# A change to a kernel

A Trainium2 kernel in Tile. Each change is traced through the code before it is run; then its result is given, and at the end why.

## The inputs

From the reference program:

~~~python
D_MODEL = 1024
BATCH = 1
SEQ = 2048
DEPTH = 1
CTX_LEN = 256
GRID_W = 64
W_CONV = D_MODEL
W_LRU = D_MODEL
LRU_BLOCKS = 8
LRU_BW = W_LRU // LRU_BLOCKS
CONV_A_WIDTH = 3
CONV_B_WIDTH = 4
LRU_C = 8.0
RMS_EPS = 1e-6
PROJ_WIDTHS = (W_CONV, W_CONV, W_CONV, W_CONV, W_LRU, W_LRU, D_MODEL, D_MODEL)
SPLIT_POINTS = tuple(int(v) for v in np.cumsum(PROJ_WIDTHS)[:-1])
D_IN = int(sum(PROJ_WIDTHS))
kernel_name = "hybrid_shortconv_rglru_dit_block"
_drawn_inputs = setup_inputs
def setup_inputs(seed: int = 0) -> dict:
    key = jax.random.key(seed)
    ks = jax.random.split(key, 20)
    f32 = jnp.float32
    nrm = lambda k, shape, s: jax.random.normal(k, shape, f32) * s
    x = nrm(ks[0], (BATCH, SEQ, D_MODEL), 1.0)
    c = nrm(ks[1], (BATCH, D_MODEL), 1.0)
    ctx = nrm(ks[2], (BATCH, CTX_LEN, D_MODEL), 1.0)
    c_ctx = nrm(ks[3], (D_MODEL,), 1.0)
    w_ada = nrm(ks[4], (DEPTH, D_MODEL, 3 * D_MODEL), D_MODEL ** -0.5)
    b_ada = nrm(ks[5], (DEPTH, 3 * D_MODEL), 0.02)
    norm_g = 1.0 + nrm(ks[6], (DEPTH, D_MODEL), 0.05)
    w_in = nrm(ks[7], (DEPTH, D_MODEL, D_IN), D_MODEL ** -0.5)
    conv3_w = nrm(ks[8], (DEPTH, CONV_A_WIDTH, W_CONV), CONV_A_WIDTH ** -0.5)
    conv4_w = nrm(ks[9], (DEPTH, CONV_B_WIDTH, W_LRU), CONV_B_WIDTH ** -0.5)
    conv4_b = nrm(ks[10], (DEPTH, W_LRU), 0.02)
    lru_wr = nrm(ks[11], (DEPTH, 2, LRU_BLOCKS, LRU_BW, LRU_BW), LRU_BW ** -0.5)
    lru_br = nrm(ks[12], (DEPTH, 2, W_LRU), 0.02)
    lru_wi = nrm(ks[13], (DEPTH, 2, LRU_BLOCKS, LRU_BW, LRU_BW), LRU_BW ** -0.5)
    lru_bi = nrm(ks[14], (DEPTH, 2, W_LRU), 0.02)
    a_pow = jax.random.uniform(ks[15], (DEPTH, 2, W_LRU), f32, 0.9, 0.999)
    base = a_pow ** (1.0 / LRU_C)
    lru_lambda = jnp.log(base) - jnp.log1p(-base)
    w_out_a = nrm(ks[16], (DEPTH, W_CONV, D_MODEL), W_CONV ** -0.5)
    w_out_b = nrm(ks[17], (DEPTH, W_LRU, D_MODEL), W_LRU ** -0.5)
    w_o = nrm(ks[18], (DEPTH, D_MODEL, D_MODEL), D_MODEL ** -0.5)
    final_g = 1.0 + nrm(ks[19], (D_MODEL,), 0.05)
    return {"x": x, "c": c, "ctx": ctx, "c_ctx": c_ctx, "w_ada": w_ada, "b_ada": b_ada,
            "norm_g": norm_g, "w_in": w_in, "conv3_w": conv3_w, "conv4_w": conv4_w,
            "conv4_b": conv4_b, "lru_wr": lru_wr, "lru_br": lru_br, "lru_wi": lru_wi,
            "lru_bi": lru_bi, "lru_lambda": lru_lambda, "w_out_a": w_out_a,
            "w_out_b": w_out_b, "w_o": w_o, "final_g": final_g}
def setup_inputs(seed=0):
    import zlib
    import numpy as np
    out = dict(_drawn_inputs(seed))
    spreads = {}
    factors = {'ctx': 10.762, 'lru_br': 26.868, 'lru_bi': 8.0}
    for name, (base, spread) in spreads.items():
        noise = np.random.default_rng([zlib.crc32(name.encode()), seed]).standard_normal(out[name].shape)
        drawn = base * np.exp(spread * noise) if base else spread * noise
        out[name] = __import__('jax').numpy.asarray(drawn.astype(out[name].dtype))
    for name, factor in factors.items():
        out[name] = (out[name] * factor).astype(out[name].dtype)
    return out
~~~

## The kernel

This version passes the check below.

~~~python
from contextlib import ExitStack
import concourse.bass as bass
import concourse.tile as tile
from concourse import mybir
from concourse._compat import with_exitstack
F32 = mybir.dt.float32
F32R = mybir.dt.float32r
AF = mybir.ActivationFunctionType
ALU = mybir.AluOpType
PSUM = bass.MemoryType.PSUM
P = 128
D = 1024
K = D // P
SEQ = 2048
CTX = 256
T = 512
NT = SEQ // T
ROW = 64
EPS = 1e-6
PARAMS = (("g", K), ("bada", 3 * K), ("w3", 3 * K), ("w4", 4 * K), ("b4", K), ("br", 2 * K),
          ("bi", 2 * K), ("lam", 2 * K), ("fg", K), ("c", K), ("cc", K))
NPAR = sum(n for _, n in PARAMS)
@with_exitstack
def trunk(ctx: ExitStack, tc: tile.TileContext, par, eye2, xT, ctxT, wada, wgate, crow, win, woa, wob, wo, lru, out):
    nc = tc.nc
    act, dve, pe = nc.scalar, nc.vector, nc.tensor
    A = act.activation
    def load(dst, src):
        nc.sync.dma_start(out=dst, in_=src)
    def stt(o, a, s, b, op0, op1, **kw):
        dve.scalar_tensor_tensor(o, a, s, b, op0=op0, op1=op1, **kw)
    M, AD, SU = ALU.mult, ALU.add, ALU.subtract
    ps = ctx.enter_context(tc.tile_pool(name="ps", bufs=6, space=PSUM))
    bd = ctx.enter_context(tc.tile_pool(name="bd", bufs=2, space=PSUM))
    cst = ctx.enter_context(tc.tile_pool(name="cst", bufs=1))
    big = ctx.enter_context(tc.tile_pool(name="big", bufs=4))
    wp = ctx.enter_context(tc.tile_pool(name="wp", bufs=2))
    def acc(name):
        return ps.tile([P, T], F32, tag="acc", name=name)
    h_dram = tc.dram_tile([2, P, K, T], F32, name="h_dram")
    pk_dram = tc.dram_tile([K, 2, P, 3, T], F32, name="pk_dram")
    yl_dram = tc.dram_tile([K, NT, P, T], F32, name="yl_dram")
    pa_dram = tc.dram_tile([K, NT, P, T], F32, name="pa_dram")
    ctx.enter_context(tc.manual_schedule())
    pr = cst.tile([P, NPAR], F32, name="pr")
    load(pr, par)
    eye = cst.tile([2, 2], F32, name="eye")
    load(eye, eye2)
    pv, o = {}, 0
    for nme, n in PARAMS:
        pv[nme] = pr[:, o:o + n]
        o += n
    def col(nme, j):
        return pv[nme][:, j:j + 1]
    ones = cst.tile([P, P], F32, name="ones")
    dve.memset(ones, 1.0)
    epsd = cst.tile([P, 1], F32, name="epsd")
    dve.memset(epsd, EPS)
    sc = cst.tile([P, K, 2], F32, name="sc")
    A(sc[:, :, 0], pv["c"], AF.Sigmoid)
    A(sc[:, :, 1], pv["cc"], AF.Sigmoid)
    dve.tensor_mul(sc[:, :, 0], sc[:, :, 0], pv["c"])
    dve.tensor_mul(sc[:, :, 1], sc[:, :, 1], pv["cc"])
    ns = cst.tile([P, 2 * K], F32, name="ns")
    hs = cst.tile([P, 2 * K], F32, name="hs")
    st = cst.tile([P, K, 2], F32, name="st")
    ab = cst.tile([P, 2, 2, K], F32, name="ab")
    gate = cst.tile([P, K], F32, name="gate")
    order = []
    for hf in range(2):
        for c in range(K):
            order += [win[4 * K + c], win[2 * K + c], win[c], win[K + c], win[3 * K + c]]
        order += [win[6 * K + d] for d in range(K)]
        order += [woa[d] for d in range(K)]
    for hf in range(2):
        order += [win[5 * K + c] for c in range(K)]
        order += [win[7 * K + d] for d in range(K)]
        order += [wob[d] for d in range(K)]
        order += [wo[d] for d in range(K)]
    raws, parts, special = {}, {}, {}
    def fetch(i):
        if i < len(order) and i not in raws:
            raws[i] = wp.tile([P, K, P], F32, tag="wr", name=f"wr{i}")
            load(raws[i], order[i])
    def split(i):
        if i >= len(order):
            return
        fetch(i)
        if i in special:
            hi, lo = special[i]()
        else:
            hi = wp.tile([P, K, P], F32R, tag="wh", name=f"wh{i}")
            lo = wp.tile([P, K, P], F32R, tag="wl", name=f"wl{i}")
        A(hi, raws[i], AF.Copy)
        dve.tensor_sub(lo, raws[i], hi)
        parts[i] = (hi, lo)
        fetch(i + 1)
    def gemm(dst, w, x, passes=(0, 1, 2), ks=range(K)):
        (wh, wl), (xh, xl) = w, x
        for j in passes:
            a, b = ((wh, xh), (wl, xh), (wh, xl))[j]
            for k in ks:
                pe.matmul(dst, a[:, k, :], b[:, k, :], start=j == 0 and k == 0, stop=j == 2 and k == K - 1)
    def unit(i, t, x, mid=None):
        a = acc(f"a{i}_{t}")
        if mid:
            gemm(a, parts[i], x[t], (0,))
            mid()
            gemm(a, parts[i], x[t], (1, 2))
        else:
            gemm(a, parts[i], x[t])
        return a
    def rsq(dst, ss, tmp):
        A(dst, ss, AF.Ln, bias=epsd, scale=1.0 / D)
        A(dst, dst, AF.Exp, scale=-0.5)
        stt(tmp, dst, -0.5 / D, dst, M, M)
        stt(tmp, ss, D * EPS, tmp, AD, M)
        stt(dst, tmp, 1.5, dst, AD, M)
    def bcast_sum(src):
        a = acc("ss")
        n = src.shape[-1]
        pe.matmul(a[:, :n], ones, src, start=True, stop=True)
        return a[:, :n]
    def pq(tag, name, dt=F32R):
        return big.tile([P, K, T], dt, tag=tag, name=name)
    def pair(tag, name):
        return [(pq(tag, f"{name}{t}h"), pq(tag, f"{name}{t}l")) for t in range(2)]
    lag = []
    def flush():
        while lag:
            lag.pop(0)()
    def put(dst, k, x):
        hi, lo = dst[0][:, k, :], dst[1][:, k, :]
        A(hi, x, AF.Copy)
        lag.append(lambda: dve.tensor_sub(lo, x, hi))
    def put_h(dst, k, x):
        hi, lo = dst[0][:, k, :], dst[1][:, k, :]
        b = ab[:, 0, 1, k:k + 1]
        A(hi, x, AF.Identity, bias=b)
        lag.append(lambda: stt(lo, x, b, hi, AD, SU))
    def mod(x, rs, k, v=0):
        stt(x, x, ab[:, v, 0, k:k + 1], rs, M, M)
    hT = pair("P", "hA")
    cxs = ExitStack()
    cx = cxs.enter_context(tc.tile_pool(name="cx", bufs=1))
    hc = cx.tile([P, K, CTX], F32, name="hc")
    xs = [pq("Q", f"xs{t}", F32) for t in range(2)]
    qt = pq("Q", "qt", F32)
    rss = [qt[:, 0, :], qt[:, 1, :], qt[:, 2, :CTX]]
    w23 = []
    def square(x, n, key, j):
        sq = qt[:, key:K:K - 1 - key, :n] if j == 0 else qt[:, 3 + 2 * (j % 2):5 + 2 * (j % 2), :n]
        A(sq, x[:, 2 * j:2 * j + 2, :], AF.Square)
        return sq
    def sums(x, n, key):
        s2 = square(x, n, key, 0)
        for j in range(1, K // 2):
            dve.tensor_add(s2, s2, square(x, n, key, j))
        dve.tensor_add(rss[key], rss[key], qt[:, K - 1, :n])
    def newton(key, n, b):
        tmp_, r = qt[:, K - 1, :n], rss[key]
        stt(tmp_, r, -0.5 / D, r, M, M)
        stt(tmp_, b, D * EPS, tmp_, AD, M)
        stt(r, tmp_, 1.5, r, AD, M)
    def hmod(t, *ks):
        for k in ks:
            mod(xs[t][:, k, :], rss[t], k)
    def hput(t, *ks):
        for k in ks:
            put_h(hT[t], k, xs[t][:, k, :])
    def los(n):
        for _ in range(n):
            lag.pop(0)()
    def rln(key, b):
        A(rss[key], b, AF.Ln, bias=epsd, scale=1.0 / D)
        A(rss[key], rss[key], AF.Exp, scale=-0.5)
    def hcmod(k):
        mod(hc[:, k, :], rss[2], k, 1)
        A(hc[:, k, :], hc[:, k, :], AF.Identity, bias=ab[:, 1, 1, k:k + 1])
    def wdest(j):
        def f():
            if not w23:
                w23.append(pq("Q", "w23"))
            return [w23[0][:, :, (2 * j + h) * P:(2 * j + h + 1) * P] for h in range(2)]
        return f
    def wdest4():
        w = pq("Q", "w4x")
        return w[:, :, 0:P], w[:, :, P:2 * P]
    special[2], special[3], special[4] = wdest(0), wdest(1), wdest4
    with tc.tile_pool(name="s0", bufs=1) as s0:
        wcs = {}
        def xload(t):
            for j in range(2):
                k = slice(j * K // 2, (j + 1) * K // 2)
                load(xs[t][:, k, :], xT[t, :, k, :])
        def wload(m, mid=None):
            wcs[m] = s0.tile([P, K, 4 * P], F32, tag="wc", name=f"wc{m}", bufs=2)
            for j in range(2):
                k = slice(j * K // 2, (j + 1) * K // 2)
                load(wcs[m][:, k, :], wada[m, :, k, :])
                if mid and j == 0:
                    xload(0)
        wload(0)
        wload(1, "x0")
        lam = pv["lam"]
        t0 = s0.tile([P, 2 * K], F32, name="t0")
        t1 = s0.tile([P, 2 * K], F32, name="t1")
        q = s0.tile([P, 2 * K], F32, name="q")
        stt(t0, lam, -1.0, lam, M, ALU.max)
        A(t0, t0, AF.Exp, scale=-1.0)
        dve.tensor_scalar(q, t0, 2.0, None, op0=AD)
        dve.reciprocal(q, q)
        dve.tensor_mul(q, q, t0)
        dve.tensor_mul(t0, q, q)
        dve.memset(t1, 1.0 / 19)
        for j in range(17, 0, -2):
            dve.tensor_mul(t1, t1, t0)
            dve.tensor_scalar(t1, t1, 1.0 / j, None, op0=AD)
        dve.tensor_mul(t1, t1, q)
        dve.tensor_scalar(q, lam, -1.0, 0.0, op0=M, op1=ALU.max)
        stt(t1, t1, 2.0, q, M, AD)
        dve.tensor_scalar(ns, t1, -8.0, None, op0=M)
        dve.tensor_scalar(hs, t1, 4.0, None, op0=M)
        rows = {}
        def matvec(m, ks=range(K)):
            if 0 in ks:
                rows[m] = acc(f"row{m}")[:2, :]
            for k in ks:
                pe.matmul(rows[m], sc[:, k, :], wcs[m][:, k, :], start=k == 0, stop=k == K - 1)
        def evac(m):
            r = rows[m]
            rows[m] = s0.tile([2, 4 * P], F32, tag="rows", name=f"rows{m}", bufs=2)
            A(rows[m], r, AF.Copy)
        def turn(m):
            mv = bd.tile([P, T], F32, tag="bd", name="mods")[:, :8].rearrange("p (a j v) -> p a j v", a=2, j=2)
            for a in range(2):
                for j in range(2):
                    q_ = (2 * a + j) * P
                    pe.matmul(mv[:, a, j, :], rows[m][:, q_:q_ + P], eye, start=True, stop=True)
            k = 2 * m
            for v in range(2):
                s_, b_ = ab[:, v, 0, k:k + 2], ab[:, v, 1, k:k + 2]
                dve.tensor_add(s_, mv[:, 0, :, v], pv["bada"][:, K + k:K + k + 2])
                dve.tensor_add(b_, mv[:, 1, :, v], pv["bada"][:, k:k + 2])
                stt(s_, s_, 1.0, pv["g"][:, k:k + 2], AD, M)
        matvec(0)
        wload(2)
        evac(0)
        sums(xs[0], T, 0)
        matvec(1, range(4))
        turn(0)
        matvec(1, range(4, 6))
        b0 = bcast_sum(rss[0])
        rln(0, b0)
        matvec(1, range(6, K))
        wload(3)
        fetch(0)
        fetch(1)
        load(hc, ctxT)
        xload(1)
        evac(1)
        newton(0, T, b0)
        matvec(2, range(5))
        turn(1)
        matvec(2, range(5, K))
        hmod(0, 0, 1)
        hput(0, 0, 1)
        hmod(0, 2, 3)
        evac(2)
        hput(0, 2, 3)
        los(4)
        matvec(3, range(4))
        turn(2)
        matvec(3, range(4, K))
        hmod(0, 4, 5)
        split(0)
        hput(0, 4, 5)
        los(2)
        split(1)
        evac(3)
        sums(hc, CTX, 2)
        aL, aG = acc("aL"), acc("aG")
        k6, k8 = range(6), range(6, K)
        def lg(p_, ks):
            for i, a in enumerate((aL, aG)):
                gemm(a, parts[i], hT[0], (p_,), ks)
        lg(0, k6)
        turn(3)
        hmod(0, 6, 7)
        hput(0, 6, 7)
        los(2)
    lg(1, k6)
    b2 = bcast_sum(rss[2])
    lg(0, k8)
    lg(1, k8)
    lg(2, range(K))
    for half in range(2):
        base = half * 7 * K
        ya = []
        with tc.tile_pool(name=f"lp{half}", bufs=1) as lp:
            def lt(tag, bufs=1, shape=(P, T), dt=F32):
                return lp.tile(list(shape), dt, tag=tag, name=tag, bufs=bufs)
            def scan(o, a, u, init):
                dve.tensor_tensor_scan(o, a, u, init, op0=M, op1=AD)
            wrs = {}
            def bd_fetch(c):
                if c < K:
                    wrs[c] = lt("br", 1, (P, 4, P))
                    load(wrs[c], lru[c])
            bd_fetch(0)
            late = []
            def step(c):
                S = {}
                i0 = base + 5 * c
                def bd_split():
                    S["bw"] = lt("bh", 1, (P, 4, P), F32R), lt("bl", 1, (P, 4, P), F32R)
                    A(S["bw"][0], wrs[c], AF.Copy)
                    dve.tensor_sub(S["bw"][1], wrs[c], S["bw"][0])
                    bd_fetch(c + 1)
                def conv4(a, xc, r):
                    A(xc, a, AF.Identity, scale=col("w4", 2 * K + c), bias=col("b4", c))
                    av = a.rearrange("p (g r) -> p g r", r=r)
                    xv = xc.rearrange("p (g r) -> p g r", r=r)
                    stt(xv[:, :, 2:], av[:, :, :r - 2], col("w4", c), xv[:, :, 2:], M, AD)
                    stt(xv[:, :, 1:], av[:, :, :r - 1], col("w4", K + c), xv[:, :, 1:], M, AD)
                    stt(xv[:, :, :r - 1], av[:, :, 1:], col("w4", 3 * K + c), xv[:, :, :r - 1], M, AD)
                def split_x(xc):
                    n = xc.shape[-1]
                    xh, xl = lt("xh", 1, dt=F32R)[:, :n], lt("xl", 1, dt=F32R)[:, :n]
                    A(xh, xc, AF.Copy)
                    dve.tensor_sub(xl, xc, xh)
                    S["x"] = (xh, xl)
                def alloc_gates(t, n=T):
                    pk = lt("pk", 2, (P, 3, T))
                    if n == T or c:
                        r = [lt(x) for x in ("rf", "if", "af", "rb")]
                    else:
                        r = [lt("sg", 2), lt("sg", 2), lt("af"), lt("cn", 2)]
                    S[t, 0] = [x[:, :n] for x in r[:3]]
                    S[t, 1] = [r[3][:, :n], pk[:, 1, :n], pk[:, 0, :n]]
                    S[t] = pk
                def bdmm(t, d, n=T):
                    (bh, bl), (xh, xl) = S["bw"], S["x"]
                    S["g"] = g = []
                    p_ = bd.tile([P, T], F32, tag="bd", name="bdp") if n < T else None
                    for j in range(2):
                        if n < T:
                            q_ = p_[:, j * n:(j + 1) * n]
                        else:
                            q_ = bd.tile([P, T], F32, tag="bd", name="bdp")
                        for m, (w, v) in enumerate(((bh, xh), (bl, xh), (bh, xl))):
                            pe.matmul(q_, w[:, 2 * d + j, :], v, start=m == 0, stop=m == 2)
                        g.append(q_)
                def sig(t, d):
                    for q_, dst, b in zip(S["g"], S[t, d], ("br", "bi")):
                        A(dst, q_, AF.Sigmoid, bias=col(b, d * K + c))
                def decay(t):
                    for d in range(2):
                        r, i, a = S[t, d]
                        A(a, r, AF.Exp, scale=ns[:, d * K + c:d * K + c + 1])
                        A(r, r, AF.Tanh, scale=hs[:, d * K + c:d * K + c + 1])
                    for d in range(2):
                        A(S[t, d][0], S[t, d][0], AF.Sqrt)
                def drive(t, xc, d):
                    r, i, a = S[t, d]
                    dve.tensor_mul(i, i, xc)
                    stt(r, a, 1.0, r, AD, M)
                    dve.tensor_mul(i, i, r)
                def cx_gemm(w=None):
                    a = acc("ac")[:, :CTX]
                    for k in range(K):
                        pe.matmul(a, (raws[i0] if w is None else w)[:, k, :], hc[:, k, :], start=k == 0, stop=k == K - 1)
                    S["xcc"] = lt("xc" if c else "gc", 2)[:, :CTX]
                    conv4(a, S["xcc"], CTX)
                    split_x(S["xcc"])
                def cx_bd():
                    alloc_gates("c", CTX)
                    for d in range(2):
                        bdmm("c", d, CTX)
                        sig("c", d)
                def cx_scan():
                    pk = S["c"]
                    drive("c", S["xcc"], 0)
                    r, i, a = S["c", 0]
                    scan(pk[:, 2, :CTX], a, i, 0.0)
                    dve.tensor_copy(st[:, c, 0:1], pk[:, 2, CTX - 1:CTX])
                    drive("c", S["xcc"], 1)
                    r, i, a = S["c", 1]
                    scan(i[:, ::-1], a[:, ::-1], i[:, ::-1], 0.0)
                    dve.tensor_copy(st[:, c, 1:2], i[:, 0:1])
                def conv_x(t, a):
                    S["xc", t] = lt("xc", 2)
                    conv4(a, S["xc", t], ROW)
                def gc(t, a):
                    S["gc", t] = lt("gc", 2)
                    A(S["gc", t], a, AF.Copy)
                def scans(t):
                    pk = S[t]
                    drive(t, S["xc", t], 0)
                    r, i, a = S[t, 0]
                    init = st[:, c, 0:1] if t == 0 else S[0][:, 2, T - 1:T]
                    scan(pk[:, 2, :], a, i, init)
                    drive(t, S["xc", t], 1)
                    if half == 0:
                        load(pk_dram[c, t], pk)
                    if t == 1:
                        dve.tensor_copy(st[:, c, 0:1], pk[:, 2, T - 1:T])
                        if half == 1:
                            for tt in (1, 0):
                                pk = S[tt]
                                init = st[:, c, 1:2] if tt else S[1][:, 1, 0:1]
                                scan(pk[:, 1, ::-1], pk[:, 0, ::-1], pk[:, 1, ::-1], init)
                                dve.tensor_add(pk[:, 2, :], pk[:, 2, :], pk[:, 1, :])
                                load(yl_dram[c, 2 + tt], pk[:, 2, :])
                            dve.tensor_copy(st[:, c, 1:2], S[0][:, 1, 0:1])
                def conv3(t, a):
                    cv = S["gc", t]
                    dve.tensor_mul(cv, a, cv)
                    y = S["y", t] = lt("cn", 2)
                    dve.tensor_scalar(y, cv, col("w3", K + c), None, op0=M)
                    cv_, yv = (z.rearrange("p (g r) -> p g r", r=ROW) for z in (cv, y))
                    stt(yv[:, :, 1:], cv_[:, :, :ROW - 1], col("w3", c), yv[:, :, 1:], M, AD)
                    stt(yv[:, :, :ROW - 1], cv_[:, :, 1:], col("w3", 2 * K + c), yv[:, :, :ROW - 1], M, AD)
                def gb(t, a):
                    dve.tensor_mul(S["y", t], S["y", t], a)
                def zs(t, a):
                    sg = S["sg", t] = lt("sg", 2)
                    A(sg, a, AF.Sigmoid)
                def zp(t, a):
                    sg = S["sg", t]
                    dve.tensor_mul(sg, sg, a)
                    dve.tensor_mul(S["y", t], S["y", t], sg)
                    flush()
                    if not ya:
                        ya.extend(pair("Q", f"ya{half}"))
                    put(ya[t], c, S["y", t])
                def za(t, a):
                    zs(t, a)
                    zp(t, a)
                if half == 0 and c == 0:
                    split(2)
                    w0 = lt("pk", 2, (P, 3, T))[:, :2, :].rearrange("p a (b n) -> p (a b) n", n=P)
                    load(w0, order[0])
                    sums(xs[1], T, 1)
                    split(3)
                    load(h_dram[0], xs[0])
                    conv_x(0, aL)
                    bd_split()
                    bs = []
                    aV = unit(2, 0, hT, lambda: bs.append(bcast_sum(rss[1])))
                    b1 = bs[0]
                    A(rss[2], b2, AF.Ln, bias=epsd, scale=1.0 / D)
                    A(rss[1], b1, AF.Ln, bias=epsd, scale=1.0 / D)
                    A(rss[1], rss[1], AF.Exp, scale=-0.5)
                    A(rss[2], rss[2], AF.Exp, scale=-0.5)
                    newton(1, T, b1)
                    newton(2, CTX, b2)
                    gc(0, aG)
                    hmod(1, 0, 1)
                    hput(1, 0, 1)
                    for k in range(K):
                        hcmod(k)
                    split(4)
                    aB = unit(3, 0, hT)
                    cx_gemm(w0)
                    hmod(1, 2, 3, 4, 5, 6, 7)
                    hput(1, 2, 3, 4, 5, 6, 7)
                    aZ = unit(4, 0, hT)
                    cx_bd()
                    flush()
                    split_x(S["xc", 0])
                    load(h_dram[1], xs[1])
                    a = unit(0, 1, hT)
                    alloc_gates(0)
                    bdmm(0, 0)
                    decay("c")
                    conv3(0, aV)
                    gb(0, aB)
                    conv_x(1, a)
                    sig(0, 0)
                    split(5)
                    cx_scan()
                    a = unit(1, 1, hT)
                    bdmm(0, 1)
                    sig(0, 1)
                    split_x(S["xc", 1])
                    split(6)
                    decay(0)
                    gc(1, a)
                    a = unit(2, 1, hT)
                    alloc_gates(1)
                    bdmm(1, 0)
                    sig(1, 0)
                    scans(0)
                    conv3(1, a)
                    a = unit(3, 1, hT)
                    bdmm(1, 1)
                    sig(1, 1)
                    zs(0, aZ)
                    decay(1)
                    gb(1, a)
                    zp(0, aZ)
                    a = unit(4, 1, hT)
                    late.extend((lambda: scans(1), lambda: za(1, a)))
                    return
                if half == 0:
                    cx_gemm()
                bd_split()
                if late:
                    late.pop(0)()
                a = unit(i0, 0, hT)
                if half == 0:
                    cx_bd()
                if late:
                    late.pop(0)()
                conv_x(0, a)
                if half == 0:
                    decay("c")
                    cx_scan()
                split_x(S["xc", 0])
                flush()
                a = unit(i0, 1, hT)
                split(i0 + 2)
                conv_x(1, a)
                a = unit(i0 + 1, 0, hT)
                gc(0, a)
                alloc_gates(0)
                bdmm(0, 0)
                sig(0, 0)
                a = unit(i0 + 1, 1, hT)
                bdmm(0, 1)
                split(i0 + 3)
                gc(1, a)
                sig(0, 1)
                split_x(S["xc", 1])
                decay(0)
                a = unit(i0 + 2, 0, hT)
                conv3(0, a)
                scans(0)
                a = unit(i0 + 2, 1, hT)
                alloc_gates(1)
                bdmm(1, 0)
                split(i0 + 4)
                sig(1, 0)
                conv3(1, a)
                a = unit(i0 + 3, 0, hT)
                bdmm(1, 1)
                sig(1, 1)
                decay(1)
                gb(0, a)
                a = unit(i0 + 3, 1, hT)
                split(i0 + 5)
                gb(1, a)
                scans(1)
                a = unit(i0 + 4, 0, hT)
                za(0, a)
                a = unit(i0 + 4, 1, hT)
                split(i0 + 6)
                za(1, a)
            for c in range(K):
                step(c)
            flush()
        if half == 0:
            cxs.close()
        with tc.tile_pool(name=f"op{half}", bufs=1) as op:
            sgs, rst, xps = {}, {}, {}
            def xfetch(n):
                if half == 0 and n < 16:
                    xps[n] = op.tile([P, 2, T], F32, tag="xp", name=f"xp{n}", bufs=3)
                    load(xps[n], xT[2 + n % 8 // 4, :, 2 * (n % 4):2 * (n % 4) + 2, :])
            xfetch(0)
            xfetch(1)
            i0 = base + 5 * K
            for n in range(2 * K):
                d, t = n // 2, n % 2
                a = unit(i0 + d, t, hT)
                if t:
                    split(i0 + d + 2)
                s = sgs[d, t] = op.tile([P, T], F32, tag="sm", name="sm", bufs=16)
                A(s, a, AF.Sigmoid)
                if half == 0 and n < 8:
                    tt, x = 2 + n // 4, xps.pop(n)
                    if n % 4 == 0:
                        rst[tt] = op.tile([P, T], F32, tag=f"ss{tt}", name=f"ss{tt}")
                    for j in range(2):
                        if n % 4 == 0 and j == 0:
                            A(rst[tt], x[:, 0, :], AF.Square)
                        else:
                            A(x[:, j, :], x[:, j, :], AF.Square)
                            dve.tensor_add(rst[tt], rst[tt], x[:, j, :])
                    xfetch(n + 2)
                if half == 0 and n in (8, 10):
                    tt = 2 + (n - 8) // 2
                    rsq(rst[tt], bcast_sum(rst[tt]), op.tile([P, T], F32, tag="tm", name="tm2"))
            if half == 0:
                hN = pair("P", "hB")
            i0 = base + 6 * K
            for n in range(2 * K):
                d, t = n // 2, n % 2
                a = unit(i0 + d, t, ya)
                if t:
                    split(i0 + d + 2)
                s = sgs[d, t]
                dve.tensor_mul(s, s, a)
                load(pa_dram[d, 2 * half + t], s)
                if half == 0 and n < 8:
                    x, tt = xps.pop(8 + n), n // 4
                    for j in range(2):
                        k = 2 * (n % 4) + j
                        mod(x[:, j, :], rst[2 + tt], k)
                        put_h(hN[tt], k, x[:, j, :])
                    flush()
                    xfetch(n + 10)
        if half == 0:
            hT = hN
    bp = ctx.enter_context(tc.tile_pool(name="bp", bufs=1))
    tail = []
    def w4(name):
        return bp.tile([P, 2, T], F32, tag="w4", name=name, bufs=8)
    def tmp(name):
        return bp.tile([P, T], F32, tag="tp", name=name, bufs=7)
    LAST = ((1, 0, T), (0, 0, T // 2), (0, T // 2, T // 2))
    lds, ldq = [], []
    for half in (1, 0):
        h2 = slice(2 * half, 2 * half + 2)
        lds += [yl_dram[d, h2].rearrange("t p n -> p t n") for d in range(K)]
        lds += [pa_dram[d, h2].rearrange("t p n -> p t n") for d in range(K)]
        if half == 1:
            lds += [xT[h2, :, d, :].rearrange("t p n -> p t n") for d in range(K)]
        else:
            lds += [xT[t, :, 2 * j:2 * j + 2, n:n + m] for t, n, m in LAST for j in range(4)]
    def ld_fetch():
        if lds:
            src = lds.pop(0)
            x = bp.tile([P, 2, T], F32, tag="ld", name="ld", bufs=2)[:, :, :src.shape[-1]]
            load(x, src)
            ldq.append(x)
    def ld():
        x = ldq.pop(0)
        ld_fetch()
        return x
    def norm_out(zt, ss, n, dsts):
        rsq(ss, bcast_sum(ss), tmp("tm3")[:, :n])
        out_jobs = []
        for d in range(K):
            def job(d=d):
                z = zt(d)
                stt(z, z, col("fg", d), ss, M, M)
                if dsts(d):
                    load(*dsts(d))
            out_jobs.append(job)
        return out_jobs
    for half in (1, 0):
        base = 14 * K + (1 - half) * 4 * K
        yb = pair("Q" if half else "P", f"yb{half}")
        if half == 1:
            ld_fetch()
            cb = w4("cb")
            cv = cb.rearrange("p t n -> p (t n)")
            sb = w4("sb")
            sv = sb.rearrange("p t n -> p (t n)")
            load(cv, crow.broadcast_to([P, D]))
            A(sv, cv, AF.Sigmoid)
            dve.tensor_mul(cv, cv, sv)
        for c in range(K):
            if half == 1:
                wg = w4("wg").rearrange("p t n -> p (t n)")
                load(wg, wgate[c])
            yl = ld()
            for t in range(2):
                a = unit(base + c, t, hT)
                if t:
                    split(base + c + 2)
                flush()
                s = tmp("sz")
                A(s, a, AF.Sigmoid)
                dve.tensor_mul(s, s, a)
                dve.tensor_mul(s, s, yl[:, t, :])
                put(yb[t], c, s)
                if half == 1 and t == 0:
                    stt(wg, wg, 1.0, cv, M, M, accum_out=gate[:, c:c + 1])
                if tail:
                    tail.pop(0)()
        flush()
        while tail:
            tail.pop(0)()
        if half == 1:
            dve.tensor_add(gate, gate, pv["bada"][:, 2 * K:])
        sgs, pks = {}, {}
        def pk_fetch(n):
            if half == 1 and n < 2 * K:
                pks[n] = [tmp("pk") for _ in range(3)]
                for j in range(3):
                    load(pks[n][j], pk_dram[n // 2, 1 - n % 2, :, j, :])
        pk_fetch(0)
        i0 = base + K
        for n in range(2 * K):
            d, t = n // 2, n % 2
            if t == 0:
                sgs[d] = w4("smb")
            a = unit(i0 + d, t, hT)
            if t:
                split(i0 + d + 2)
            A(sgs[d][:, t, :], a, AF.Sigmoid)
            if half == 1:
                pk_fetch(n + 1)
                ab_, ub, hf = pks.pop(n)
                dve.tensor_tensor_scan(ub[:, ::-1], ab_[:, ::-1], ub[:, ::-1], st[:, d, 1:2], op0=M, op1=AD)
                dve.tensor_copy(st[:, d, 1:2], ub[:, 0:1])
                dve.tensor_add(hf, hf, ub)
                load(yl_dram[d, 1 - t], hf)
        mg = pair("P" if half else "Q", f"mg{half}")
        i0 = base + 2 * K
        for d in range(K):
            pa = ld()
            for t in range(2):
                a = unit(i0 + d, t, yb)
                if t:
                    split(i0 + d + 2)
                flush()
                s = tmp("mgt")
                dve.tensor_mul(s, sgs[d][:, t, :], a)
                dve.tensor_add(s, s, pa[:, t, :])
                put(mg[t], d, s)
        flush()
        i0 = base + 3 * K
        zs = {}
        if half == 1:
            hT = pair("Q", "hC")
            hxs = {}
            def hx_fetch(n):
                if n < 2 * K:
                    hxs[n] = tmp("hx")
                    load(hxs[n], h_dram[n // K, :, n % K, :])
            ssq = [tmp(f"ssq{t}") for t in range(2)]
            hx_fetch(0)
            hx_fetch(1)
            for d in range(K):
                xt = ld()
                z = zs[d] = w4("z")
                for t in range(2):
                    n = 2 * d + t
                    a = unit(i0 + d, t, mg)
                    if t:
                        split(i0 + d + 2)
                    stt(z[:, t, :], a, gate[:, d:d + 1], xt[:, t, :], M, AD)
                    flush()
                    hx = hxs.pop(n)
                    put_h(hT[n // K], n % K, hx)
                    hx_fetch(n + 2)
                    if d == 0:
                        A(ssq[t], z[:, t, :], AF.Square)
                    else:
                        s = tmp("sqt")
                        A(s, z[:, t, :], AF.Square)
                        dve.tensor_add(ssq[t], ssq[t], s)
            flush()
            def start(t, zs=zs, ssq=ssq):
                tail.extend(norm_out(
                    lambda d: zs[d][:, t, :], ssq[t], T,
                    lambda d: (out[d, :, (2 + t) * T:(3 + t) * T], zs[d][:, t, :])))
            tail.append(lambda: (start(0), start(1)))
        else:
            for j in range(K):
                def dest(j=j):
                    if "w" not in zs:
                        zs["w"] = [pq("P", f"wo{n}") for n in range(4)]
                    q_ = slice((j % 4) * P, (j % 4 + 1) * P)
                    return [zs["w"][2 * h + j // 4][:, :, q_] for h in range(2)]
                if j >= 2:
                    special[i0 + j] = dest
            for t, n0, n in LAST:
                ss = tmp("ss")[:, :n]
                sl = slice(n0, n0 + n)
                for d in range(K):
                    if d % 2 == 0:
                        xt = ld()
                        if n0 == 0:
                            zs[t, d // 2] = w4("z")
                    z = zs[t, d // 2][:, d % 2, sl]
                    a = acc("ao")[:, :n]
                    gemm(a, parts[i0 + d], [v[:, :, sl] for v in mg[t]])
                    if t:
                        split(i0 + d + 2)
                    stt(z, a, gate[:, d:d + 1], xt[:, d % 2, :], M, AD)
                    if d == 0:
                        A(ss, z, AF.Square)
                    else:
                        s = tmp("sqt")[:, :n]
                        A(s, z, AF.Square)
                        dve.tensor_add(ss, ss, s)
                    if tail:
                        tail.pop(0)()
                def begin(t=t, n0=n0, n=n, ss=ss, sl=sl):
                    tail.extend(norm_out(
                        lambda d: zs[t, d // 2][:, d % 2, sl], ss, n,
                        lambda d: d % 2 and (
                            out[d - 1:d + 1, :, t * T + n0:t * T + n0 + n].rearrange("d p n -> p d n"),
                            zs[t, d // 2][:, :, sl])))
                tail.append(begin)
            while tail:
                tail.pop(0)()
def kernel(**inputs):
    import numpy as _np
    import concourse.bacc as _bacc
    import concourse.tile as _tile
    from concourse import mybir as _mybir
    from concourse.bass_utils import run_bass_kernel_spmd as _run
    g = {k: _np.asarray(v) for k, v in inputs.items()}
    def cols(v):
        return v.reshape(-1, P).T
    def blocks(w):
        return w.reshape(K, P, -1, P).transpose(2, 1, 0, 3)
    par = _np.concatenate([cols(v) for v in (
        g["norm_g"], g["b_ada"], g["conv3_w"], g["conv4_w"], g["conv4_b"], g["lru_br"], g["lru_bi"],
        g["lru_lambda"], g["final_g"], g["c"], g["c_ctx"])], axis=1)
    wa = g["w_ada"][0]
    ss = wa[:, :2 * D].reshape(K, P, 2, 4, 2 * P)[:, :, ::-1].transpose(3, 1, 0, 2, 4).reshape(4, P, K, 4 * P)
    lw = _np.stack([g["lru_wr"][0], g["lru_wi"][0]], axis=1)
    feed = {
        "par": par,
        "eye2": _np.eye(2, dtype=_np.float32),
        "xT": g["x"][0].reshape(NT, T, K, P).transpose(0, 3, 2, 1),
        "ctxT": g["ctx"][0].reshape(CTX, K, P).transpose(2, 1, 0),
        "wada": ss,
        "wgate": wa[:, 2 * D:].T.reshape(K, P, D),
        "crow": g["c"].reshape(1, D),
        "win": blocks(g["w_in"][0]),
        "woa": blocks(g["w_out_a"][0]),
        "wob": blocks(g["w_out_b"][0]),
        "wo": blocks(g["w_o"][0]),
        "lru": lw.transpose(2, 3, 0, 1, 4).reshape(K, P, 4, P),
    }
    feed = {k: _np.ascontiguousarray(v) for k, v in feed.items()}
    nc = _bacc.Bacc("TRN2", target_bir_lowering=False, num_devices=1)
    args = [nc.dram_tensor(k, v.shape, _mybir.dt.from_np(v.dtype), kind="ExternalInput").ap()
            for k, v in feed.items()]
    o = nc.dram_tensor("outT", (K, P, SEQ), F32, kind="ExternalOutput").ap()
    with _tile.TileContext(nc) as tc:
        trunk(tc, *args, o)
    r = _run(nc, [feed], core_ids=[0])
    y = r.results[0]["outT"]
    return _np.ascontiguousarray(y.reshape(D, SEQ).T).reshape(1, SEQ, D)
~~~

## The check

Each version is built for the chip and then run in the instruction-level simulator with its race detector on. The run must end, and the outputs must be finite and agree with the reference within bounds. A version can fail by a data race, a semaphore race, a deadlock, NaN or inf, wrong values, a read of memory that it has not written, or a refusal by the build. The simulator fills memory that was never written with NaN and refuses most reads of bytes that still belong to an earlier tile. Tile gives a tile its slot at its first write; tiles of one tag take their slots in the order in which the code first writes them, while other ready work may be reordered; a deadlock over slots is found when the kernel is built.

## Change 1, to the kernel above

~~~diff
--- before.py
+++ after.py
@@ -82,7 +82,10 @@
         if i < len(order) and i not in raws:
             raws[i] = wp.tile([P, K, P], F32, tag="wr", name=f"wr{i}")
             load(raws[i], order[i])
-    def split(i):
+    def split_lo(i):
+        hi, lo = parts[i]
+        dve.tensor_sub(lo, raws[i], hi)
+    def split(i, now=True):
         if i >= len(order):
             return
         fetch(i)
@@ -92,8 +95,9 @@
             hi = wp.tile([P, K, P], F32R, tag="wh", name=f"wh{i}")
             lo = wp.tile([P, K, P], F32R, tag="wl", name=f"wl{i}")
         A(hi, raws[i], AF.Copy)
-        dve.tensor_sub(lo, raws[i], hi)
         parts[i] = (hi, lo)
+        if now:
+            split_lo(i)
         fetch(i + 1)
     def gemm(dst, w, x, passes=(0, 1, 2), ks=range(K)):
         (wh, wl), (xh, xl) = w, x
@@ -291,9 +295,10 @@
         los(2)
     lg(1, k6)
     b2 = bcast_sum(rss[2])
+    lg(2, k6)
     lg(0, k8)
     lg(1, k8)
-    lg(2, range(K))
+    lg(2, k8)
     for half in range(2):
         base = half * 7 * K
         ya = []
@@ -446,9 +451,12 @@
                     load(h_dram[0], xs[0])
                     conv_x(0, aL)
                     bd_split()
-                    bs = []
-                    aV = unit(2, 0, hT, lambda: bs.append(bcast_sum(rss[1])))
-                    b1 = bs[0]
+                    aV = acc("aV")
+                    gemm(aV, parts[2], hT[0], (0,))
+                    gemm(aV, parts[2], hT[0], (1,), range(5))
+                    b1 = bcast_sum(rss[1])
+                    gemm(aV, parts[2], hT[0], (1,), range(5, K))
+                    gemm(aV, parts[2], hT[0], (2,))
                     A(rss[2], b2, AF.Ln, bias=epsd, scale=1.0 / D)
                     A(rss[1], b1, AF.Ln, bias=epsd, scale=1.0 / D)
                     A(rss[1], rss[1], AF.Exp, scale=-0.5)
@@ -460,11 +468,15 @@
                     hput(1, 0, 1)
                     for k in range(K):
                         hcmod(k)
-                    split(4)
+                    split(4, False)
+                    hmod(1, 2, 3, 4)
+                    hput(1, 2)
                     aB = unit(3, 0, hT)
                     cx_gemm(w0)
-                    hmod(1, 2, 3, 4, 5, 6, 7)
-                    hput(1, 2, 3, 4, 5, 6, 7)
+                    split_lo(4)
+                    hput(1, 3, 4)
+                    hmod(1, 5, 6, 7)
+                    hput(1, 5, 6, 7)
                     aZ = unit(4, 0, hT)
                     cx_bd()
                     flush()
@@ -501,7 +513,7 @@
                     gb(1, a)
                     zp(0, aZ)
                     a = unit(4, 1, hT)
-                    late.extend((lambda: scans(1), lambda: za(1, a)))
+                    late.extend((lambda: scans(1), lambda: zs(1, a), lambda: zp(1, a)))
                     return
                 if half == 0:
                     cx_gemm()
@@ -519,6 +531,8 @@
                     cx_scan()
                 split_x(S["xc", 0])
                 flush()
+                if late:
+                    late.pop(0)()
                 a = unit(i0, 1, hT)
                 split(i0 + 2)
                 conv_x(1, a)
~~~

### Trace

1. Hunks in order.
 - `split` is divided. `split_lo(i)` holds the DVE subtraction into `lo`, and `now=False` leaves it out. Tags: `wr` (2 slots), `wh`/`wl`, and the special `Q` tiles.
 - `lg(2, range(K))` becomes `lg(2, k6)` earlier and `lg(2, k8)` last. Banks of `aL`, `aG`.
 - `aV` is built by explicit gemms, with `b1 = bcast_sum(rss[1])` placed inside pass 1, after k=0..4. Tag `acc`, 6 banks.
 - `split(4, False)`, with `hmod`/`hput` of tile 1 moved around `aB` and `cx_gemm(w0)`, then `split_lo(4)`.
 - `late` holds three closures instead of two: `scans(1)`, `zs(1, a)`, `zp(1, a)`.
 - A third `late.pop(0)()` stands after `flush()` and before `unit(i0, 1, hT)`. Tags `sg`, `cn`, `Q` and the list `lag`.

2. Does the deferred `lo` of weight 4 lose its source or arrive late? `split(4, False)` runs `A(hi, raws[4])` and `fetch(5)`. With 2 `wr` slots, `raws[5]` takes the slot of `raws[3]`, last read in `split(3)`. `raws[6]` comes only with `split(5)`, after `split_lo(4)`. `parts[4]` is set before `split_lo` reads it. The first reader of `lo` is `aZ = unit(4, 0, hT)`, after `split_lo(4)` in the code, so the bytes are written first.

3. `w4x` is the fifth `Q` tile after `xs0`, `xs1`, `qt` and `w23` fill the four slots. It needs `xs0`, whose last access is `load(h_dram[0], xs[0])`, earlier in the code. Its first write is still the `A(hi, ...)`. The slot is available.

4. The accumulation groups `aL`/`aG`. Start is set only at j=0, k=0, in `lg(0, k6)`. Stop is at j=2, k=7, in `lg(2, k8)`. The pairs (pass, k) are 0,1,2 over k=0..5 and 0,1,2 over k=6,7, which makes 24 matmuls per bank, each once. `lg(2, k6)` reads `xl` for k=0..5. Those come from `los(4)` (k 0-3) and `los(2)` (k 4-5), both before it. No clear lands in the middle of a group.

5. `aV`: pass 0 has 8 matmuls, pass 1 has 5+3, pass 2 has 8, and the start comes once. `bcast_sum` takes its own `acc` tile, so its start flag touches another bank. By the Trainium skill's page on PSUM, a `first_mm` clears bits only in the bank it writes. The order of `acc` first writes stays `b2`, `aV`, `b1`, `aB`, as before. Closed.

6. The `hmod` moves. Before, k=2..7 came after `cx_gemm`. Now k=2,3,4 come before `aB`, and 5,6,7 after. Each k is scaled once, and each `hput(1, k)` follows its `hmod`: 0,1; then 2; then 3,4; then 5,6,7. The eight lagged subtractions all go out at `flush()` after `cx_bd()`, before `load(h_dram[1], xs[1])` and `unit(0, 1, hT)`. Closed.

7. The late list in `step(1)`. First pop: `scans(1)` after `bd_split()`. Second pop: `zs(1, a)` after `cx_bd()`. Then `conv_x(0, a)`, `decay("c")`, `cx_scan()`, `split_x`, `flush()`, third pop: `zp(1, a)`. The closure's `a` is the local of `step(0)`, not rebound after the lambda. Its bank is held across one more unit's work. Between step 0's `unit(4, 1, hT)` and the third pop only `ac` and `unit(i0, 0)` take `acc` banks, well within 6.

8. `sg` has 2 slots. Step 0 writes two for the context gates, then `zs(0)` and `zs(1)`. The next `sg` is in `za(0, a)` of step 1, after `zp(1)`. No cycle here.

9. What does `zp(1, a)` leave behind? It ends in `put(ya[t], c, S["y", t])`, which issues `A(hi, x, AF.Copy)` and appends `dve.tensor_sub(lo, x, hi)` to `lag`, where x is step 0's `S["y", 1]`, a `cn` tile. Before the change, `za(1, a)` ran at the second pop and the `flush()` after `split_x` issued that subtraction. Now the `flush()` stands ahead of the pop, so the subtraction stays in `lag`.

10. Where is the next flush? Following step 1: `unit(i0, 1)`, `split(i0 + 2)`, `conv_x(1)`, `gc(0)`, gates, `gc(1)`, `decay(0)`, `conv3(0, a)`, `scans(0)`, `conv3(1, a)`, `sig`, `decay(1)`, `gb`, `scans(1)`, `za(0, a)`. None of `unit`, `split`, `gc`, `conv3`, `gb` or `scans` calls `flush`. The first one is inside `zp` of `za(0, a)`, after both `conv3` calls.

11. The `cn` slots (bufs=2) by first write:
 - #1: `rb` stand-in of the context gates in step 0, finished by `cx_scan()`.
 - #2: step 0 `y0`. Its lagged subtraction goes out at step 1's `flush()`.
 - #3: step 0 `y1`, in #1's slot. Its last reader is the pending subtraction.
 - #4: step 1 `y0`, in `conv3(0, a)`. It takes #2's slot, which is free.
 - #5: step 1 `y1`, in `conv3(1, a)`, `dve.tensor_scalar(y, cv, ...)`. It needs #3 or #4. #4 is read by `gb(0, a)` and `zp(0, a)` later. #3 is read by the subtraction issued inside that same `zp(0, a)`.

12. Both candidates are thus released only by DVE instructions that stand after the `tensor_scalar` in code order. The body is under `ctx.enter_context(tc.manual_schedule())`, and the `lag` device itself places DVE work by code position. In that order a blocked write holds the later subtraction. That is a cycle: #5 waits for a release, and the release waits for an instruction behind #5.

13. Could the subtraction be hoisted? It is ready in data terms, so a free scheduler might issue it early and free #3. The printed manual-schedule line speaks against that, though its definition is not in view.

14. Do later steps repeat it? In step 2, `late` is empty, and step 1's last `put` is flushed before `conv3`. Only the hand-over from step 0 to step 1 is affected, and that is enough to stop the build.

15. Weighing: the arithmetic, accumulation flags and weight slots hold. The one fault is the pending subtraction holding `cn` #3 across `conv3(1, a)` of step 1. It is fixed by code order and precedes any numeric result. The forecast is a slot deadlock, found when the kernel is built. The residual doubt is a scheduler that reorders ready DVE work.

Verdict before the run: it deadlocks (chance of passing: 7 in 100).

### Result

The version deadlocked.

~~~text
DeadlockException: Deadlock detected!
Tile cn_1161 (needed by I-1162, InstTensorScalarPtr from kernel.py::425) is waiting for a slot of tag 'cn' (without tag= or offset=, a tile's tag is its name) of pool 'lp0' (bufs=2); all of that tag's slots are held by cn_1102, cn_753.
If the tiles on a line above must be live at the same time, raise bufs= for their tag or give some of them another tag.
  line 853, in kernel: with _tile.TileContext(nc) as tc:
~~~

## Trying a fix

Steps 9 to 12 found this fault: cn_1161 is most likely their #5, and cn_753 and cn_1102 the holders #3 and #4. The `flush()` must follow the third pop, so that the subtraction `zp(1, a)` leaves is issued before `conv3(1, a)`.

~~~diff
--- before.py
+++ after.py
@@ -531,7 +531,7 @@
                     cx_scan()
                 split_x(S["xc", 0])
-                flush()
                 if late:
                     late.pop(0)()
+                flush()
                 a = unit(i0, 1, hT)
                 split(i0 + 2)
~~~

`zp(1, a)` still stands after `split_x`, and its own `flush()` empties the older entry, which frees step 0's `y0`. The outer `flush()` then issues the subtraction of `y1`, so both `cn` slots are free before step 1's two `conv3` calls. No tile or bank is added. `ya` takes its four `Q` slots from `xs1`, `qt`, `w23` and `w4x`, all used up by then. A hidden fault in the other hunks remains possible but looks unlikely. Chance of passing: 92 in 100.

The patched version passed the check.

The run confirms that the repaired order builds and passes the check; it was not run on a chip. The patch cures the fault and keeps all of change 1, `zp(1, a)` at the third pop included. It gives up only the deferral of one subtraction behind later DVE work. By the same reasoning a second `flush()` between the third pop and `conv3(1, a)` would also serve, so the first one need not be moved; that was not run. No run tested the other hunks alone.

## Why change 1 failed

The slot rule comes from the message: a tag with all its slots held gives a further tile nothing until a holder is released. The order comes from the code, under `tc.manual_schedule()`: a subtraction kept in `lag` is issued only at a flush or by `los`, and until then it keeps its source tile live.

In the kernel before the change, `za(1, a)` ran at the second pop, ahead of the `flush()` that follows `split_x(S["xc", 0])`.

On a chip. The build stops while the instructions are being ordered, so no program exists and nothing reaches a chip.

The trace in hindsight. The forecast was right, by the real cause. Steps 9 to 12 decided it.

Step 7 is false in "held across one more unit's work": between the second and third pops no `unit` is called, so the count is zero. Step 12 is false in "released only by DVE instructions": `put` also reads `y` with `A(hi, x, AF.Copy)` on the Scalar engine. The blocking reader of step 0's second `y` is still the lagged subtraction.

Step 12 rested on `manual_schedule`, whose definition is not printed. The result settles step 13's doubt for this build: the subtraction was not hoisted. The patched version passed with that subtraction issued earlier in the code.

To carry over. When a call that appends deferred work is moved past a flush, find the next flush. The source tile keeps its slot until then, so check that each first write of its tag before that flush can take another slot whose tile has already been released.
